# A change to a kernel

A Trainium2 kernel in raw Bass. Each change is traced through the code before it is run; then its result is given, and at the end why.

## The inputs

From the reference program:

~~~python
D_MODEL = 1024
BATCH = 1
SEQ = 512
DEPTH = 2
HEAD_DIM = 64
N_ATTN_HEADS = 8
ATTN_WIDTH = N_ATTN_HEADS * HEAD_DIM
DILATED_PATTERNS = ((128, 1), (512, 4), (2048, 16))
ROPE_THETA = 10000.0
NEG_INF = -1e30
N_DELTA_HEADS = 4
DELTA_DK = 128
DELTA_DV = 128
DELTA_K_WIDTH = N_DELTA_HEADS * DELTA_DK
DELTA_V_WIDTH = N_DELTA_HEADS * DELTA_DV
DELTA_CONV = 4
DELTA_CHUNK = 64
MIX_WIDTH = ATTN_WIDTH + DELTA_V_WIDTH
IN_COLS = 3 * ATTN_WIDTH + 2 * DELTA_K_WIDTH + 2 * DELTA_V_WIDTH + 2 * N_DELTA_HEADS
D_FF = 2816
FFN_CONV = 3
EPS = 1e-6
CHUNK = 64
POOL_WIDTH = D_MODEL // 2
POOL_WINDOWS = (2, 4, 8, 16)
N_POOL_GROUPS = len(POOL_WINDOWS)
POOL_GROUP = POOL_WIDTH // N_POOL_GROUPS
ATTN_WIDTH_2 = D_MODEL - POOL_WIDTH
N_HEADS = ATTN_WIDTH_2 // HEAD_DIM
ROPE_DIM = HEAD_DIM // 4
ROPE_THETA_2 = 500000.0
IDX_HEADS = 8
IDX_DIM = 64
IDX_ROPE_DIM = IDX_DIM // 4
TOPK_MAX = 256
Q_BLOCK = 64
D_FF_2 = 4 * D_MODEL
IN_WIDTH = sum(SPLITS)
def setup_inputs(seed=0):
    out = dict(first_inputs(seed))
    for name, value in second_inputs(seed + 1).items():
        if name != "x":
            out[name + "_2"] = value
    return out
def setup_inputs(seed=0):
    import zlib
    import numpy as np
    out = dict(_drawn_inputs(seed))
    spreads = {}
    factors = {'ffn_conv_b': 3.306,
     'g_pre_mix_2': 3.429,
     'pool_scale_2': 4.934,
     'g_post_mix_2': 4.716,
     'g_pre_ffn_2': 4.478,
     'g_post_ffn_2': 5.022}
    for name, (base, spread) in spreads.items():
        noise = np.random.default_rng([zlib.crc32(name.encode()), seed]).standard_normal(out[name].shape)
        drawn = base * np.exp(spread * noise) if base else spread * noise
        out[name] = __import__('jax').numpy.asarray(drawn.astype(out[name].dtype))
    for name, factor in factors.items():
        out[name] = (out[name] * factor).astype(out[name].dtype)
    return out
~~~

## The kernel

This version passes the check below. Parts that the changes do not touch are left out, as marked.

~~~python
from contextlib import ExitStack
import math
import numpy as np
import concourse.bass as bass
from concourse import mybir
F32 = mybir.dt.float32
F32R = mybir.dt.float32r
I32 = mybir.dt.int32
ALU = mybir.AluOpType
ACT = mybir.ActivationFunctionType
AX_X = mybir.AxisListType.X
P = 128
S = 512
D = 1024
KD = D // P
NT = S // P
LAYERS = 2
EPS = 1e-6
NEG = -1e30
REMOVED = -3e38
H1 = 8
HD = 64
HN = 4
CH = 64
# ... lines 25 to 55 left out
HALVES_IN = 20
def mixer_order():
# ... lines 58 to 67 left out
    for m, step in enumerate(scans[1]):
        out.append(step)
        upto = HALVES_IN * (m + 1) // len(scans[1])
# ... lines 71 to 86 left out
EVENTS = len(EVENT_OF)
def ev_pre(t, k):
    return EVENT_OF["pre", t, k]
# ... lines 90 to 109 left out
    FILL.append(tuple(range(_f, _f + _k)))
    _f += _k
assert _f == 4 * KD
HALVES_AT = {n: [i // 4 for i in steps if i % 4 == 3] for n, steps in enumerate(FILL)}
TWO_PI = (6.28125, 0.0019350051879882812, 2 * math.pi - 6.28125 - 0.0019350051879882812)
# ... lines 115 to 121 stand in the diff
    _o += _w
CONST_W = -(-_o // 16) * 16
CONST_FIRST = CAT["cos1"][0]
PAR1 = [("pre", 8), ("post", 8), ("preff", 8), ("postff", 8), ("dconv", 12 * DCONV), ("dnorm", 1),
# ... lines 126 to 128 left out
    at, o = {}, 0
    for n, w in table:
        at[n] = (o, w)
# ... lines 132 to 136 left out
def constants():
    c = np.zeros((P, CONST_W), np.float32)
    def put(name, v):
        o, w = CAT[name]
        c[:, o:o + w] = v
# ... lines 142 to 144 left out
    put("cos1", np.cos(ang))
    put("sin1", np.sin(ang))
    dist = p[:, None] - (np.arange(S)[None] - (S - P))
    count = ((dist >= 0) & (dist <= 128)).astype(np.float64) + ((dist >= 0) & (dist % 4 == 0)) + ((dist >= 0) & (dist % 16 == 0))
    put("count", np.where(count > 0, np.log(np.maximum(count, 1)), NEG))
    for name, half, rot in (("turn1", 32, 64), ("turn2", 8, 16)):
        m = np.zeros((P, P), np.float32)
# ... lines 152 to 157 left out
        put(name, m)
    put("ident", np.eye(P))
    put("ones", 1.0)
    j, i = p[:, None], p[None]
    same = j // CH == i // CH
# ... lines 163 to 171 stand in the diff
    put("eps", EPS)
    put("one", 1.0)
    put("qscale", -0.5 * math.log(128.0) - math.log(2.0))
    put("kscale", -math.log(2.0))
    put("halfpi", math.pi / 2)
    return c
class Signal:
    def __init__(self, ctx, nc, name, per, credit=0):
        self.sem = ctx.enter_context(nc.semaphore(name))
        self.per, self.credit = per, credit
    def at(self, w, k):
        return self.credit + (LAYERS * self.per[0] if w.b else 0) + w.L * self.per[w.b] + k
class Where:
    def __init__(self, b, L):
        self.b, self.L = b, L
def build(nc, d):
    ctx = ExitStack()
    with ctx:
        def sb(name, shape, dt, c=ctx):
            return c.enter_context(nc.sbuf_tensor(name, shape, dt))
# ... lines 192 to 204 left out
        sq = sb("sq", [P, 2, S], F32)
        piece = sb("piece", [P, 2, S], F32)
        rstd = sb("rstd", [P, S], F32)
        rope2 = sb("rope2", [P, 2, S], F32)
# ... lines 209 to 215 stand in the diff
            hidL1 = sb("hidL1", [P, NJ, S], F32R, share)
        with ExitStack() as share:
            qT1 = sb("qT1", [P, 4, S], F32, share)
            kT1 = sb("kT1", [P, 4, S], F32, share)
            v1 = sb("v1", [P, NT, S], F32, share)
            dq = sb("dq", [P, HN, S], F32, share)
            dk = sb("dk", [P, HN, S], F32, share)
            dv = sb("dv", [P, HN, S], F32, share)
            kdec = sb("kdec", [P, NT, HN, P], F32, share)
            qkT = sb("qkT", [P, NT, HN, P], F32, share)
            zT = sb("zT", [P, HN, S], F32, share)
            eb = [sb(f"eb{i}", [P, HN, P], F32, share) for i in range(2)]
            ab = [sb(f"ab{i}", [P, HN, P], F32, share) for i in range(2)]
            xb = [sb(f"xb{i}", [P, HN, P], F32, share) for i in range(2)]
            xtb = [sb(f"xtb{i}", [P, HN, P], F32, share) for i in range(2)]
            mb = [sb(f"mb{i}", [P, HN, P], F32, share) for i in range(2)]
            vn = sb("vn", [P, HN, P], F32, share)
            state = sb("state", [P, HN, P], F32, share)
            gv = sb("gv", [P, 340], F32, share)
# ... lines 235 to 275 left out
        bank = [ctx.enter_context(nc.psum_tensor(f"bank{i}", [P, S], F32)) for i in range(8)]
        ACC = bank[0:2]
        STAT = bank[2]
        DB = bank[0:3]
        SC = bank[3:5]
        PT, OA, TRO = bank[5:8]
        OSUM, R1, WARM = bank[5], bank[6], bank[4]
        THIRD, FOURTH = bank[5], bank[7]
        MIX = (bank[2], bank[7])
        def cst(name, a=0, b=None):
            o, n = CAT[name]
            return const[:, o + a:o + (n if b is None else b)]
        def prm(w, name, a, b):
            o = (PA2 if w.b else PA1)[name][0]
            return par[:, o + a:o + b]
        def prmd(w, name, i):
# ... lines 292 to 348 left out
        d_free = [signal(f"d_free{b}", len(range(b, EVENTS, 3)), 0) for b in range(3)]
        gr_exp = signal("gr_exp", 4, 0)
        e_in = signal("e_in", 4, 0)
        e_ready = signal("e_ready", 4, 0)
        qdec_ready = signal("qdec_ready", 4, 0)
        xt_ready = signal("xt_ready", 4, 0)
        lt_ready = signal("lt_ready", 20, 0)
# ... lines 356 to 370 left out
        pos_in = ctx.enter_context(nc.semaphore("pos_in"))
        rope_sin_in = ctx.enter_context(nc.semaphore("rope_sin_in"))
        rope_ready = ctx.enter_context(nc.semaphore("rope_ready"))
        stored = ctx.enter_context(nc.semaphore("stored"))
# ... lines 375 to 380 stand in the diff
            return ap.unsqueeze(2).broadcast_to([P, HN, n])
        def over_heads(ap, h=HN):
            return ap.unsqueeze(1).broadcast_to([P, h, ap.shape[-1]])
        def gcol(a, b=None):
            return gv[:, a:a + 16 if b is None else b]
        BA, XA, AX, E1, EBV, SP_, BETA, G_, SM, KDI, KD_, EG, GLB, BG, EA, HB = (
            0, 32, 48, 64, 80, 96, 112, 128, 144, 208, 224, 240, 256, 288, 304, 324)
        def tile4(a, t):
            return gv[:, a + 4 * t:a + 4 * t + 4]
        ao1 = eb[1][:, 0:2, :]
        ATT = ((qT1, kT1, v1, sc1, pt1, ao1, st1, 0, N_ATT1), (qT2, kT2, v2, sc2, pt2, ao2, st2, 4, N_ATT2))
        MN, SUM, RS = 0, 4, 8
        def bias_of(b, i):
            if b == 0:
                return cst("count", S - P * (i + 1), S)
# ... lines 396 to 418 left out
        DSTAT = (bank[5], bank[6], bank[2], bank[0])
# ... lines 420 to 462 left out
        def _(sp):
            sp.dma_start(const[:, 0:CONST_FIRST], d["const"][:, 0:CONST_FIRST]).then_inc(const_in, 16)
            def load(w, src, i2, s):
# ... lines 466 to 468 left out
                sp.dma_start(dst, src).then_inc(loaded[s].sem, 16)
# ... lines 470 to 474 left out
            def halves(w, name, first_unit, p):
                second, j = divmod(p - HALF_OF[w.b][0], 4)
                src = d[name][bass.ds(first_unit + 2 * j, 2), :, 512 * second:512 * second + 512]
# ... lines 478 to 500 left out
            sp.wait_ge(x_ready.sem, x_ready.at(Where(1, LAYERS), 0))
            sp.dma_start(d["out"], x[:, :, :]).then_inc(stored, 16)
            sp.wait_ge(stored, 16)
            for s in range(2):
                sp.wait_ge(loaded[s].sem, loaded[s].at(Where(1, LAYERS), 16))
            sp.wait_ge(par_loaded.sem, par_loaded.at(Where(1, LAYERS), 16))
        @block.gpsimd
        def _(pool):
            for ring in (w_lo, piece_lo):
                pool.nop().then_inc(ring.sem, ring.credit)
            def w_low(w, i2, s):
                pool.wait_ge(w_hi.sem, w_hi.at(w, 2 * i2 + s + 1))
                pool.wait_ge(unit_done.sem, unit_done.at(w, 2 * i2 + s - 1))
                pool.tensor_tensor(wL[:, s, :], raw[:, s, :], wH[:, s, :].bitcast(F32),
                                   ALU.subtract).then_inc(w_lo.sem, 1)
            def next_low(w, i2, s):
                w_low(w, i2 + 1, s)
            def third_low(w, half):
# ... lines 519 to 522 left out
                pool.tensor_tensor(lo, raw[:, 0, :], hi.bitcast(F32), ALU.subtract).then_inc(w_lo.sem, 1)
            def fourth_low(w, half):
                p = FIRST[w.b][half] + 3
                pool.wait_ge(w_hi.sem, w_hi.at(w, p + 1))
                pool.tensor_tensor(wL[:, 1, :], raw[:, 1, :], wH[:, 1, :].bitcast(F32),
                                   ALU.subtract).then_inc(w_lo.sem, 1)
            def low_of(w, p):
                if w.b and p == WPOOL:
                    pool.wait_ge(w_hi.sem, w_hi.at(w, p + 1))
                    pool.tensor_tensor(pwL[:, :], raw[:, p % 2, 0:S], pwH[:, :].bitcast(F32),
                                       ALU.subtract).then_inc(w_lo.sem, 1)
                else:
                    w_low(w, p // 2, p % 2)
            def piece_low(w, n, src, dst, hi, shape=lambda ap: ap):
                pool.wait_ge(piece_hi.sem, piece_hi.at(w, n + 1))
                pool.tensor_tensor(dst, shape(src), hi.bitcast(F32), ALU.subtract).then_inc(piece_lo.sem, 1)
            def layer_params(w):
                pool.wait_ge(par_in.sem, par_in.at(w, 1))
                pool.wait_ge(h_low.sem, h_low.at(w, KD))
                pool.dma_start(par_next[:, :], d["par"][w.L + (w.b * LAYERS + 1)]).then_inc(par_loaded.sem, 16)
                pool.wait_ge(gw_hi.sem, gw_hi.at(w, 1))
# ... lines 544 to 551 stand in the diff
                w_low(Where(0, 0), 0, s)
            for q in range(4):
                pool.wait_ge(x_in[q], 16)
                pool.nop().then_inc(x_ready.sem, 2)
            for L in range(LAYERS):
                w = Where(0, L)
# ... lines 558 to 567 left out
                for kind, a, k in ORDER:
# ... lines 569 to 575 left out
                    if kind == "pre" and k == 4:
                        for t in (2 * a, 2 * a + 1):
                            pool.wait_ge(xt_ready.sem, xt_ready.at(w, t + 1))
                            level(w, t, 1)
                    if kind == "pre" and k in (5, 8, 11, 14):
                        l = (k - 5) // 3 + 1
                        for t in (2 * a, 2 * a + 1):
                            pool.wait_ge(d_done.sem, d_done.at(w, ev_pre(t, k) + 1))
# ... lines 584 to 650 left out
        def _(act):
            for ring in (w_hi, unit_done, *acc_free, sq_used, sc_read, turn_done, ix_used):
                act.nop().then_inc(ring.sem, ring.credit)
            def w_high(w, i2, s):
                act.wait_ge(loaded[s].sem, loaded[s].at(w, 16 * (i2 + 1)))
                act.wait_ge(unit_done.sem, unit_done.at(w, 2 * i2 + s - 1))
                act.activation(wH[:, s, :], raw[:, s, :], ACT.Copy).then_inc(w_hi.sem, 1)
            def high_of(w, p):
                if w.b and p == WPOOL:
                    act.wait_ge(loaded[p % 2].sem, loaded[p % 2].at(w, 16 * (p // 2 + 1)))
                    act.activation(pwH[:, :], raw[:, p % 2, 0:S], ACT.Copy).then_inc(w_hi.sem, 1)
# ... lines 662 to 665 left out
            def third_high(w, half):
                p = FIRST[w.b][half] + 2
                act.wait_ge(loaded[0].sem, loaded[0].at(w, 16 * (p // 2 + 1)))
                act.activation(third_of(w, half)[0], raw[:, 0, :], ACT.Copy).then_inc(w_hi.sem, 1)
            def fourth_high(w, half):
# ... lines 671 to 673 left out
                act.activation(wH[:, 1, :], raw[:, 1, :], ACT.Copy).then_inc(w_hi.sem, 1)
# ... lines 675 to 678 left out
            def piece_high(w, n, src, dst, shape=lambda ap: ap):
                act.wait_ge(piece_ready.sem, piece_ready.at(w, n + 1))
                act.activation(dst, shape(src), ACT.Copy).then_inc(piece_hi.sem, 1)
            def square(w, r, s, src, scale=1.0):
                act.wait_ge(sq_used.sem, sq_used.at(w, r - 1))
                act.activation(sq[:, s, :], src, ACT.Square, scale=scale).then_inc(sq_ready.sem, 1)
# ... lines 685 to 688 left out
            def norm(w, half):
# ... lines 690 to 705 left out
                if half == 0:
                    use_table(EXP)
                    act.activation(par[:, :], par_next[:, :], ACT.Copy).then_inc(par_in.sem, 1)
                    narrow_gates(w)
                act.wait_ge(norm_spread.sem, norm_spread.at(w, half + 1))
                act.activation(rstd[:, :], STAT[:, :], ACT.Copy).then_inc(rstd_ready.sem, 1)
            def narrow_gates(w):
                act.wait_ge(par_in.sem, par_in.at(w, 1))
                act.activation(gwH[:, :], prm(w, "gates", 0, KD * 8), ACT.Copy).then_inc(gw_hi.sem, 1)
            def turn_input(w, j, i2, s, bank_i, scale):
                unit_wait(w, i2, s)
                act.wait_ge(turn_done.sem, turn_done.at(w, j - 1))
                src = THIRD if 2 * i2 + s == 2 else ACC[bank_i]
                act.activation(turn_src(w.b, j), src[:, :], ACT.Copy,
                               scale=scale).then_inc(acc_free[bank_i].sem, 1)
            def attention(w, n):
# ... lines 722 to 729 left out
                if 0 <= m < 32:
# ... lines 731 to 734 left out
                    act.activation(pt[:, m % 2, 0:wd], PT[:, 0:wd], ACT.Copy).then_inc(pt_copied.sem, 1)
# ... lines 736 to 747 left out
            def first_half(w, h):
# ... lines 749 to 753 left out
                act.activation(MT[w.b][:, h, :], half_bank(w.b, h, 0)[:, :], ACT.Copy).then_inc(acc_free[bk].sem, 1)
# ... lines 755 to 787 left out
            for L in range(LAYERS):
# ... lines 789 to 829 left out
                for kind, a, k in ORDER:
# ... lines 831 to 834 left out
                    elif kind == "pieces":
                        act.wait_ge(unit_done.sem, unit_done.at(w, 28))
                        for f in range(4):
                            piece_high(w, N_ATT1 + f, att_piece(0, f), att_place(w, f, hH), heads)
                    elif kind == "hout":
                        first_half(w, a)
                    elif kind == "small":
                        act.wait_ge(kd_in.sem, kd_in.at(w, 1))
                        act.activation(gcol(KD_, KD_ + 16), gcol(KDI, KDI + 16), ACT.Exp)
                        act.activation(gcol(EG, EG + 16), gcol(SM, SM + 16), ACT.Exp)
                        act.activation(gcol(GLB, GLB + 32), gcol(SM + 32, SM + 64), ACT.Exp)
                        act.drain().then_inc(kd_out.sem, 1)
                    elif kind == "pre":
                        for t in (2 * a, 2 * a + 1):
                            e = ev_pre(t, k)
                            free = d_free[e % 3]
                            if k in (0, 4, 5, 8, 11, 14, 17, 21, 22):
                                act.wait_ge(d_done.sem, d_done.at(w, e + 1))
# ... lines 853 to 865 stand in the diff
                                act.activation(dk[:, :, t * P:t * P + P], heads(DB[e % 3][:, :]), ACT.Copy).then_inc(free.sem, 1)
                    elif kind == "scan" and k == 0 and a == 4:
                        use_table(SILU)
                        for h in range(HN):
                            act.wait_ge(acc_free[h % 2].sem, acc_free[h % 2].at(w, 13 + h // 2))
                            act.activation(zT[:, h, :], zT[:, h, :], ACT.Silu).then_inc(z_ready.sem, 1)
                    elif kind == "scan" and k == 2:
                        e = ev_scan(a, 2)
                        act.wait_ge(d_done.sem, d_done.at(w, e + 1))
                        act.activation(dq[:, :, a * CH:a * CH + CH],
                                       DB[e % 3][:, 0:HN * CH].rearrange("p (h c) -> p h c", c=CH),
                                       ACT.Copy).then_inc(d_free[e % 3].sem, 1)
                act.drain()
                use_table(ROOT)
                for h in range(HN):
                    square(w, 16 + h, h % 2, dq[:, h, :])
# ... lines 882 to 884 left out
                act.activation(root[:, 0, :], TRO[:, 0:4 * NT], ACT.Sqrt, bias=cst("eps"),
# ... lines 886 to 925 left out
            for L in range(LAYERS):
# ... lines 927 to 966 left out
                for c in range(FCHUNKS):
# ... lines 968 to 971 left out
                    for k in range(KD):
# ... lines 973 to 975 left out
                        if c == 0:
                            act.activation(mT2[:, k, :], ACC[bk][:, :], ACT.Copy).then_inc(acc_free[bk].sem, 1)
# ... lines 978 to 985 left out
        def _(dve):
            def new_piece(w, n):
                dve.wait_ge(piece_lo.sem, piece_lo.at(w, n - 1))
            def low(w, half, k):
                dve.wait_ge(h_high.sem, h_high.at(w, KD * half + k + 1))
                dve.scalar_tensor_tensor(hL[:, k, :], x[:, k, :], pre_weight(w, half, k), hH[:, k, :].bitcast(F32),
                                         ALU.mult, ALU.subtract).then_inc(h_low.sem, 1)
            def residual(w, half, name, after):
# ... lines 994 to 999 left out
                for k in range(KD):
# ... lines 1001 to 1003 left out
                    dve.tensor_tensor(x[:, k, :], x[:, k, :], m[:, k, :], ALU.add).then_inc(x_ready.sem, 1)
# ... lines 1005 to 1016 left out
            def sum_output(w, half, of_bank=None):
                r0 = SQ_OUT[w.b][half]
                for k in range(KD):
                    if of_bank:
                        of_bank(k)
                    if 1 <= k < KD - 1:
                        dve.wait_ge(sq_ready.sem, sq_ready.at(w, r0 + k + 1))
                        first = sq[:, 0, :] if k == 1 else SQ_SUM[w.b][:, :]
                        dve.tensor_tensor(SQ_SUM[w.b][:, :], first, sq[:, k % 2, :],
                                          ALU.add).then_inc(sq_used.sem, 2 if k == 1 else 1)
                        dve.drain()
                dve.drain().then_inc(sq_summed.sem, 1)
            def add_half(w, h):
# ... lines 1030 to 1035 left out
                dve.tensor_tensor(m[:, h, :], m[:, h, :], half_bank(w.b, h, 1)[:, :],
                                  ALU.add).then_inc(acc_free[bk].sem, 1)
# ... lines 1038 to 1061 left out
            def turn_finish(w, j):
# ... lines 1063 to 1065 left out
                if j < N_ROT[w.b]:
# ... lines 1067 to 1073 left out
                    dve.tensor_tensor(turn_dst(w.b, j), t1, t2, ALU.add).then_inc(turn_done.sem, 1)
# ... lines 1075 to 1106 left out
            def convolve(w, c):
                u = c + 12
                dve.wait_ge(conv_in.sem, conv_in.at(w, c + 1))
                for lag in (1, 2, 3):
                    last = dve.scalar_tensor_tensor(xconv(c)[:, lag:S], ACC[u % 2][:, 0:S - lag],
# ... lines 1112 to 1115 left out
                last.then_inc(acc_free[u % 2].sem, 1)
# ... lines 1117 to 1131 left out
            def delta_gates_end(w):
# ... lines 1133 to 1135 left out
                dve.reciprocal(gcol(BETA, BETA + 16), gcol(EBV, EBV + 16))
                dve.drain()
                dve.tensor_scalar(gcol(HB, HB + 16), gcol(BETA, BETA + 16), 0.5, None, ALU.mult)
                dve.tensor_tensor(gcol(G_, G_ + 16), gcol(SP_, SP_ + 16), gcol(XA, XA + 16), ALU.add)
                dve.drain()
                dve.tensor_tensor(by_head(gcol(G_, G_ + 16)), by_head(gcol(G_, G_ + 16)),
                                  over_heads(gcol(EA, EA + 4)), ALU.mult)
                dve.drain()
                dve.tensor_scalar(gcol(G_, G_ + 16), gcol(G_, G_ + 16), -1.0, None, ALU.mult)
                dve.drain().then_inc(g_ready.sem, 1)
            def delta_small(w):
                dve.wait_ge(d_done.sem, d_done.at(w, 1))
                dve.tensor_copy(gcol(SM, SM + 64), DB[0][:, 0:64]).then_inc(d_free[0].sem, 1)
                dve.drain()
                dve.tensor_tensor(gcol(KDI, KDI + 16), gcol(SM + 16, SM + 32), gcol(SM, SM + 16), ALU.subtract)
                dve.drain().then_inc(kd_in.sem, 1)
                dve.wait_ge(kd_out.sem, kd_out.at(w, 1))
                dve.tensor_tensor(gcol(BG, BG + 16), gcol(BETA, BETA + 16), gcol(EG, EG + 16), ALU.mult)
# ... lines 1154 to 1161 stand in the diff
                    dve.drain()
# ... lines 1163 to 1194 stand in the diff
                if j == 0:
                    dve.wait_ge(d_done.sem, d_done.at(w, e + 1))
                    dve.tensor_tensor(vn[p0:p0 + CH, :, :], dv[p0:p0 + CH, :, t * P:t * P + P],
                                      DB[e % 3][p0:p0 + CH, :].rearrange("p (h c) -> p h c", c=P),
                                      ALU.subtract).then_inc(d_free[e % 3].sem, 1)
                elif j == 1:
                    dve.drain()
                    dve.wait_ge(d_done.sem, d_done.at(w, e + 1))
                    for h in range(HN):
                        a = GLB + 16 * (c % 2) + 4 * t + h
                        dve.scalar_tensor_tensor(state_of(c + 1)[:, h, :], state_of(c)[:, h, :], gv[:, a:a + 1],
                                                 DB[e % 3][:, h * P:h * P + P], ALU.mult, ALU.add)
                    dve.drain().then_inc(d_free[e % 3].sem, 1)
# ... lines 1208 to 1216 left out
            def rope_arguments():
                R, N, T, A = (angles(i) for i in (2, 1, 0, 3))
# ... lines 1219 to 1238 left out
            dve.memset(eb[0][:, 0, :], 1.0).then_inc(warm_in, 1)
# ... lines 1240 to 1242 left out
            for L in range(LAYERS):
# ... lines 1244 to 1247 left out
                for u in range(24):
                    slots = ATT_AT.get(u + 1, ())
                    if 15 <= u < 23:
                        c = u - 15
                        dve.wait_ge(sq_used.sem, sq_used.at(w, 8 + c + 1))
                        dve.tensor_copy(l2_stat(c // 4)[:, c % 4, :, :], heads(STAT[:, :])).then_inc(l2_copied.sem, 1)
# ... lines 1254 to 1299 left out
                def hidden_pair(i, q, banks=ACC):
                    for s in range(2):
# ... lines 1302 to 1306 left out
                        for lag in (1, 2):
                            last = dve.scalar_tensor_tensor(
# ... lines 1309 to 1313 left out
                        last.then_inc(acc_free[s].sem, 1)
# ... lines 1315 to 1326 left out
            def index_score(w, y):
# ... lines 1328 to 1332 left out
                else:
                    dve.scalar_tensor_tensor(score, r, iw[:, i, h:h + 1], score, ALU.mult,
                                             ALU.add).then_inc(ix_used.sem, 1)
# ... lines 1336 to 1368 left out
            def pool_window(w, g):
# ... lines 1370 to 1373 left out
                src = u
                for step in range(g + 1):
# ... lines 1376 to 1379 left out
                    src = dst
                other = sc2[:, (g + 1) % 2, 0:win]
                dve.tensor_tensor(other, src[:, 0:win], cst("icnt", 0, win), ALU.mult)
# ... lines 1383 to 1387 left out
            for L in range(LAYERS):
# ... lines 1389 to 1415 left out
                def hidden(c, i, s, third=False):
                    bk = (33 + s) % 2
                    src = THIRD if third else ACC[bk]
# ... lines 1419 to 1429 left out
                def add_chunk(k):
                    bk = (49 + k) % 2
                    dve.wait_ge(unit_done.sem, unit_done.at(w, 46 + 32 * (FCHUNKS - 1) + 2 * k + 2))
                    dve.tensor_tensor(mT2[:, k, :], mT2[:, k, :], ACC[bk][:, :], ALU.add).then_inc(acc_free[bk].sem, 1)
# ... lines 1434 to 1436 left out
        def _(pe):
# ... lines 1438 to 1441 left out
            ident = cst("ident")
            def unit(w, i2, s, bk, a2, tiles, rhs_hi, rhs_lo, first=True, last=True, pieces=None, w0=0, done=True,
# ... lines 1444 to 1447 left out
                for k in range(tiles):
# ... lines 1449 to 1452 left out
                    for j, (wt, rhs) in enumerate(((wH, rhs_hi(k)), (wL, rhs_hi(k)), (wH, rhs_lo(k)))):
                        mm = pe.matmul((out or ACC[bk])[:, :], wt[:, s, c:c + P], rhs, start=first and k == 0 and j == 0,
# ... lines 1455 to 1462 left out
                mm.then_inc(unit_done.sem, 1)
# ... lines 1464 to 1467 left out
            def token_sums(out, squares, **group):
                for t in range(NT):
                    mm = pe.matmul(out(t), squares[:, t * P:t * P + P], cst("ones", 0, 1), **group)
                return mm
            def add_token_sums(bank_, squares, first, last):
                for t in range(NT):
                    mm = pe.matmul(bank_[:, t:t + 1], squares[:, t * P:t * P + P], cst("ones", 0, 1),
                                   start=first and t == 0, stop=last and t == NT - 1)
                return mm
            def spread_tokens(bank_, inv):
                for t in range(NT):
                    mm = pe.matmul(bank_[:, t * P:t * P + P], inv[:, t:t + 1].broadcast_to([P, P]), ident,
                                   start=True, stop=True)
                return mm
            def first_three(w, i2, banks, a2, half):
# ... lines 1483 to 1500 left out
                for s in (1, 0):
                    for k in range(KD):
# ... lines 1503 to 1506 left out
                        mm = pe.matmul(ACC[banks[s]][:, :], wH[:, s, k * P:k * P + P], hL[:, k, :], start=False,
                                       stop=k == KD - 1)
                    if s:
                        mm.then_inc(second_done.sem, 1)
                    else:
                        mm.then_inc(unit_done.sem, 2)
                for k in range(KD):
                    mm = pe.matmul(THIRD[:, :], third[0][:, k * P:k * P + P], hL[:, k, :], start=False, stop=k == KD - 1)
                mm.then_inc(unit_done.sem, 1)
# ... lines 1516 to 1527 left out
            def l2_sum(w, c):
# ... lines 1529 to 1533 left out
                pe.matmul(STAT[:, :], cst("ones"), sq[:, c % 2, :], start=True, stop=True).then_inc(sq_used.sem, 1)
            def index_logits(w, y):
# ... lines 1536 to 1540 left out
                p0 = h % 2 * HD
                pe.matmul((PT, OA)[y % 2][:, 0:P * (i + 1)], iqT[p0:p0 + HD, h // 2, i * P:i * P + P],
                          ikT[p0:p0 + HD, 0:P * (i + 1)], start=True, stop=True).then_inc(ix_done.sem, 1)
            def turn(w, j):
                src = turn_src(w.b, j)
# ... lines 1546 to 1554 left out
            def narrow(w):
                pe.wait_ge(gw_lo.sem, gw_lo.at(w, 1))
                for k in range(KD):
                    for j, (a, g) in enumerate(((hH, gwH), (hH, gwL), (hL, gwH))):
                        mm = pe.matmul(TRO[0:8, :], g[:, k * 8:k * 8 + 8], a[:, k, :],
                                       start=k == 0 and j == 0, stop=k == KD - 1 and j == 2)
                mm.then_inc(gates_raw.sem, 1)
# ... lines 1562 to 1579 left out
            def half_step(w, h, k, second):
# ... lines 1581 to 1599 left out
                mm = pe.matmul(out[:, :], wH[:, p % 2, c:c + P], low, start=False, stop=k == 3)
                if k == 3:
                    mm.then_inc(unit_done.sem if h % 2 else half_done.sem, 1)
            def gate_step(w, h, k):
# ... lines 1604 to 1611 left out
                mm = pe.matmul(out[:, :], wH[:, u % 2, c:c + P], hL[:, k, :], start=False, stop=k == KD - 1)
                if k == KD - 1:
                    mm.then_inc(unit_done.sem, 1)
            def attention(w, n, fill=()):
# ... lines 1616 to 1638 left out
                if 0 <= m < 32:
# ... lines 1640 to 1643 left out
                    for j in range(i + 1):
                        mm = pe.matmul(OA[:, 0:HD], pt[:, m % 2, j * P:j * P + P],
                                       v[:, j, (2 * f + h) * HD:(2 * f + h) * HD + HD], start=j == 0, stop=j == i)
                    mm.then_inc(pv_done.sem, 1)
                if n >= 4 and n % 2 == 0:
# ... lines 1649 to 1652 left out
                    pe.transpose(TRO[:, p % 4 * P:p % 4 * P + P], ao[:, p % 2, :], ident).then_inc(tro_done.sem, 1)
            def start(w, e, *operands):
                latest = {}
                for x_ in (e - 3, *operands):
                    latest[x_ % 3] = max(latest.get(x_ % 3, x_), x_)
                for b_, x_ in latest.items():
                    if x_ >= 0:
                        pe.wait_ge(d_free[b_].sem, d_free[b_].at(w, x_ // 3 + 1))
                return DB[e % 3]
            def delta_small(w):
# ... lines 1663 to 1667 left out
                pe.matmul(out[:, 0:16], cst("upto"), gcol(G_, G_ + 16), start=True, stop=True)
                for i, name in enumerate(("even", "odd")):
                    pe.matmul(out[i * CH:i * CH + CH, 16:32], cst(name).broadcast_to([P, CH]), gcol(G_, G_ + 16),
                              start=True, stop=True)
                    mm = pe.matmul(out[:, 32 + 16 * i:48 + 16 * i], cst(name).broadcast_to([P, P]),
                                   gcol(G_, G_ + 16), start=True, stop=True)
                mm.then_inc(d_done.sem, 1)
            def delta_pre(w, t, k):
                operands = {5: (4,), 6: (5,), 7: (5,), 18: (17, 16), 21: (20, 18), 22: (19,)}.get(k, ())
                if k in (8, 11, 14, 17):
                    operands = (k - 2,)
                elif k in (9, 12, 15, 10, 13, 16):
                    operands = ((k - 1, k - 2) if k % 3 == 0 else (k - 2, k - 3))
                e = ev_pre(t, k)
# ... lines 1682 to 1721 stand in the diff
                cc = slice(c * CH, c * CH + CH)
                e = ev_scan(c, j)
                old = state_of(c)
                if j == 0:
                    last_state = (ev_scan(c - 1, 1),) if c else ()
                    out = start(w, e, ev_pre(t, 21), ev_pre(t, 22), *last_state)
                    if c == 0:
                        pe.wait_ge(state_zero.sem, state_zero.at(w, 1))
                    for h in range(HN):
                        mm = pe.matmul(out[p0:p0 + CH, h * P:h * P + P], dk[:, h, cc], old[:, h, :],
                                       start=True, stop=True)
                elif j == 1:
                    out = start(w, e, ev_scan(c, 0))
                    for h in range(HN):
                        mm = pe.matmul(out[:, h * P:h * P + P], kdec[p0:p0 + CH, t, h, :], vn[p0:p0 + CH, h, :],
                                       start=True, stop=True)
                else:
                    out = start(w, e, *[ev_scan(c, 0)] * (c == NCH - 1))
                    pe.wait_ge(qdec_ready.sem, qdec_ready.at(w, t + 1))
# ... lines 1741 to 1750 stand in the diff
                for u in range(1, 24):
                    if u > 2:
                        unit(w, u // 2, u % 2, u % 2, u // 2, KD, h_hi, h_lo,
                             after=dict(zip((0, 3, 6), ATT_AT.get(u, ()))))
# ... lines 1755 to 1788 left out
                for h in range(HN):
                    for t in range(NT):
                        mm = pe.matmul(DSTAT[h][:, t * P:t * P + P],
                                       root[:, 1, 4 * t + h:4 * t + h + 1].broadcast_to([P, P]), ident,
                                       start=True, stop=True)
                    mm.then_inc(dn_rstd.sem, 1)
# ... lines 1795 to 1918 left out
~~~

## The check

Each version is built for the chip and then run in the instruction-level simulator with its race detector on. The run must end, and the outputs must be finite and agree with the reference within bounds. A version can fail by a data race, a semaphore race, a deadlock, NaN or inf, wrong values, a read of memory that it has not written, or a refusal by the build. The simulator fills memory that was never written with NaN and refuses most reads of bytes that still belong to an earlier tile.

## Change 1, to the kernel above

~~~diff
--- before.py
+++ after.py
@@ -115,7 +115,7 @@
 PI_BELOW = 3.1415925
 CONST = [("ident", P), ("ones", P), ("invf", 1), ("eps", 1), ("one", 1), ("qscale", 1), ("kscale", 1), ("halfpi", 1),
          ("cos1", S), ("sin1", S), ("count", S), ("turn1", P), ("turn2", P),
-         ("upto", P), ("even", 1), ("odd", 1), ("causal", P), ("level", 6 * P), ("icnt", 16)]
+         ("upto", P), ("even", 1), ("odd", 1), ("causal", CH), ("level", 6 * CH), ("unit", CH), ("icnt", 16)]
 CAT, _o = {}, 0
 for _n, _w in CONST:
     CAT[_n] = (_o, _w)
@@ -163,9 +163,11 @@
     put("upto", same & (j <= i))
     put("even", j // CH == 0)
     put("odd", j // CH == 1)
-    put("causal", np.where(same & (j <= i), 0.0, NEG))
-    put("level", np.concatenate([(i // (2 * b) == j // (2 * b)) & (i // b % 2 == 1) & (j // b % 2 == 0)
+    r, t = np.arange(P)[:, None] % CH, np.arange(CH)[None]
+    put("causal", np.where(r <= t, 0.0, NEG))
+    put("level", np.concatenate([(t // (2 * b) == r // (2 * b)) & (t // b % 2 == 1) & (r // b % 2 == 0)
                                  for b in (1, 2, 4, 8, 16, 32)], axis=1))
+    put("unit", r == t)
     put("icnt", 1.0 / np.arange(1, 17, dtype=np.float32))
     f = (np.float32(500000.0) ** (-np.arange(8, dtype=np.float32) / np.float32(8))).astype(np.float32)
     put("invf", np.where(p % 64 < 16, f[p % 8], 0.0)[:, None])
@@ -209,7 +211,7 @@
         const = sb("const", [P, CONST_W], F32)
         par_next = sb("par_next", [P, PAR_W], F32)
         gwL = sb("gwL", [P, KD * 8], F32R)
-        sb("fill_high", [P, 80], F32)
+        sb("fill_high", [P, 400], F32)
         with ExitStack() as share:
             mT1 = sb("mT1", [P, KD, S], F32, share)
             hidH1 = sb("hidH1", [P, NJ, S], F32R, share)
@@ -375,6 +377,8 @@
         warm_in = ctx.enter_context(nc.semaphore("warm_in"))
         def heads(ap):
             return ap.rearrange("p (h c) -> p h c", c=P)
+        def by_chunk(ap):
+            return ap[:, 0:HN * CH].rearrange("p (h c) -> p h c", c=CH)
         def state_of(c):
             return sq[:, 0, :].rearrange("p (h c) -> p h c", c=P) if c % 2 else state[:, :, :]
         def per_head(ap, n=P):
@@ -544,8 +548,8 @@
                 pool.tensor_tensor(gwL[:, :], prm(w, "gates", 0, KD * 8), gwH[:, :].bitcast(F32),
                                    ALU.subtract).then_inc(gw_lo.sem, 1)
             def level(w, t, l):
-                pool.tensor_tensor(eb[t % 2][:, :, :], ab[t % 2][:, :, :],
-                                   over_heads(cst("level", l * P, l * P + P)), ALU.mult).then_inc(lt_ready.sem, 1)
+                pool.tensor_tensor(eb[t % 2][:, :, 0:CH], ab[t % 2][:, :, 0:CH],
+                                   over_heads(cst("level", l * CH, l * CH + CH)), ALU.mult).then_inc(lt_ready.sem, 1)
             pool.dma_start(posi, d["pos"].partition_broadcast(P)).then_inc(pos_in, 16)
             pool.dma_start(par_next[:, :], d["par"][0]).then_inc(par_loaded.sem, 16)
             for s in range(2):
@@ -853,13 +857,13 @@
                             if k == 0:
                                 act.activation(xtb[t % 2][:, :, :], heads(DB[e % 3][:, :]), ACT.Exp).then_inc(gr_exp.sem, 1)
                                 act.wait_ge(e_in.sem, e_in.at(w, t + 1))
-                                act.activation(eb[t % 2][:, :, :], eb[t % 2][:, :, :], ACT.Exp).then_inc(e_ready.sem, 1)
+                                act.activation(eb[t % 2][:, :, 0:CH], eb[t % 2][:, :, 0:CH], ACT.Exp).then_inc(e_ready.sem, 1)
                             elif k == 4:
-                                act.activation(xb[t % 2][:, :, :], heads(DB[e % 3][:, :]), ACT.Copy).then_inc(free.sem, 1)
+                                act.activation(xb[t % 2][:, :, 0:CH], by_chunk(DB[e % 3]), ACT.Copy).then_inc(free.sem, 1)
                             elif k in (5, 8, 11, 14, 17):
                                 if k == 5 and t < 2:
                                     act.wait_ge(piece_lo.sem, piece_lo.at(w, N_ATT1 + 2))
-                                act.activation(mb[t % 2][:, :, :], heads(DB[e % 3][:, :]), ACT.Copy).then_inc(free.sem, 1)
+                                act.activation(mb[t % 2][:, :, 0:CH], by_chunk(DB[e % 3]), ACT.Copy).then_inc(free.sem, 1)
                             elif k == 21:
                                 act.activation(dv[:, :, t * P:t * P + P], heads(DB[e % 3][:, :]), ACT.Copy).then_inc(free.sem, 1)
                             elif k == 22:
@@ -1154,8 +1158,9 @@
                 dve.drain()
             def delta_pre(w, t, k):
                 e = ev_pre(t, k)
-                psum, free = heads(DB[e % 3][:, :]), d_free[e % 3].sem
-                E, A, X, XT = (r[t % 2][:, :, :] for r in (eb, ab, xb, xtb))
+                full, psum, free = heads(DB[e % 3][:, :]), by_chunk(DB[e % 3]), d_free[e % 3].sem
+                wide, wide_a = eb[t % 2][:, :, :], ab[t % 2][:, :, :]
+                E, A, X, XT = (r[t % 2][:, :, 0:CH] for r in (eb, ab, xb, xtb))
                 if k in (4, 5, 8, 11, 14, 17, 21, 22):
                     return
                 if k > 4 or k == 2:
@@ -1163,32 +1168,37 @@
                 dve.wait_ge(d_done.sem, d_done.at(w, e + 1))
                 if k == 0:
                     dve.wait_ge(gr_exp.sem, gr_exp.at(w, t + 1))
-                    dve.tensor_tensor(E, psum, over_heads(cst("causal")), ALU.add).then_inc(free, 1)
+                    for p0 in (0, CH):
+                        ch = slice(p0, p0 + CH)
+                        last = dve.tensor_tensor(eb[t % 2][ch, :, 0:CH], DB[e % 3][ch, :].rearrange(
+                            "p (h c) -> p h c", c=P)[:, :, ch],
+                            cst("causal")[ch, :].unsqueeze(1).broadcast_to([CH, HN, CH]), ALU.add)
+                    last.then_inc(free, 1)
                     dve.drain()
-                    dve.tensor_tensor(E, E, per_head(tile4(SM, t)), ALU.subtract).then_inc(e_in.sem, 1)
+                    dve.tensor_tensor(E, E, per_head(tile4(SM, t), CH), ALU.subtract).then_inc(e_in.sem, 1)
                 elif k == 1:
                     dve.wait_ge(e_ready.sem, e_ready.at(w, t + 1))
                     dve.tensor_tensor(A, psum, E, ALU.mult).then_inc(free, 1)
                 elif k == 2:
                     dve.tensor_tensor(A, psum, A, ALU.mult).then_inc(free, 1)
                 elif k == 3:
-                    dve.tensor_tensor(qkT[:, t, :, :], psum, E, ALU.mult).then_inc(free, 1)
-                    dve.tensor_tensor(dq[:, :, t * P:t * P + P], dq[:, :, t * P:t * P + P], XT,
+                    dve.tensor_tensor(qkT[:, t, :, 0:CH], psum, E, ALU.mult).then_inc(free, 1)
+                    dve.tensor_tensor(dq[:, :, t * P:t * P + P], dq[:, :, t * P:t * P + P], xtb[t % 2][:, :, :],
                                       ALU.mult).then_inc(qdec_ready.sem, 1)
                     dve.drain()
-                    dve.tensor_tensor(E, A, over_heads(cst("level", 0, P)), ALU.mult)
+                    dve.tensor_tensor(E, A, over_heads(cst("level", 0, CH)), ALU.mult)
                     dve.drain()
-                    dve.tensor_tensor(XT, over_heads(cst("ident")), E, ALU.subtract).then_inc(xt_ready.sem, 1)
+                    dve.tensor_tensor(XT, over_heads(cst("unit")), E, ALU.subtract).then_inc(xt_ready.sem, 1)
                 elif k in (6, 9, 12, 15):
                     dve.tensor_tensor(X, X, psum, ALU.subtract).then_inc(free, 1)
                 elif k in (7, 10, 13, 16, 18):
                     dve.tensor_tensor(XT, XT, psum, ALU.subtract).then_inc(free, 1)
                 elif k == 19:
-                    dve.tensor_tensor(kdec[:, t, :, :], psum, per_head(tile4(KD_, t)), ALU.mult)
-                    dve.tensor_tensor(A, psum, per_head(tile4(BG, t)), ALU.mult)
+                    dve.tensor_tensor(kdec[:, t, :, :], full, per_head(tile4(KD_, t)), ALU.mult)
+                    dve.tensor_tensor(wide_a, full, per_head(tile4(BG, t)), ALU.mult)
                     dve.drain().then_inc(free, 1)
                 elif k == 20:
-                    dve.tensor_tensor(E, psum, per_head(tile4(HB, t)), ALU.mult).then_inc(free, 1)
+                    dve.tensor_tensor(wide, full, per_head(tile4(HB, t)), ALU.mult).then_inc(free, 1)
             def delta_scan(w, c, j):
                 t, p0 = c // 2, c % 2 * CH
                 e = ev_scan(c, j)
@@ -1682,40 +1692,48 @@
                 out = start(w, e, *(ev_pre(t, o) for o in operands))
                 tc = slice(t * P, t * P + P)
                 LT, A, X, XT, M = (r[t % 2] for r in (eb, ab, xb, xtb, mb))
-                two = {}
-                if k == 0:
-                    two = {h: (gv[:, G_ + 4 * t + h:G_ + 4 * t + h + 1].broadcast_to([P, P]), cst("upto")) for h in range(HN)}
-                elif k == 1:
-                    two = {h: (gv[:, BETA + 4 * t + h:BETA + 4 * t + h + 1].broadcast_to([P, P]), ident) for h in range(HN)}
-                elif k == 2:
+                if k == 2:
                     pe.wait_ge(l2_done.sem, l2_done.at(w, 8))
-                    two = {h: (dk[:, h, tc], dk[:, h, tc]) for h in range(HN)}
-                elif k == 3:
-                    two = {h: (dk[:, h, tc], dq[:, h, tc]) for h in range(HN)}
                 elif k == 4:
                     pe.wait_ge(xt_ready.sem, xt_ready.at(w, t + 1))
                 elif k in (5, 8, 11, 14, 17):
                     l = (k - 5) // 3 + 1
                     pe.wait_ge(lt_ready.sem, lt_ready.at(w, 10 * (t // 2) + 2 * (l - 1) + t % 2 + 1))
-                    two = {h: (LT[:, h, :], X[:, h, :]) for h in range(HN)}
-                elif k in (6, 9, 12, 15):
-                    two = {h: (XT[:, h, :], M[:, h, :]) for h in range(HN)}
-                elif k in (7, 10, 13, 16, 18):
-                    two = {h: (M[:, h, :], XT[:, h, :]) for h in range(HN)}
                 elif k == 20:
                     pe.wait_ge(dn_act.sem, dn_act.at(w, 12))
-                elif k == 21:
-                    two = {h: (XT[:, h, :], LT[:, h, :]) for h in range(HN)}
-                elif k == 22:
-                    two = {h: (A[:, h, :], XT[:, h, :]) for h in range(HN)}
                 for h in range(HN):
-                    o = out[:, h * P:h * P + P]
-                    if h in two:
-                        mm = pe.matmul(o, two[h][0], two[h][1], start=True, stop=True)
-                    elif k == 4:
-                        mm = pe.transpose(o, XT[:, h, :], ident)
-                    else:
-                        mm = pe.transpose(o, (dk if k == 19 else dv)[:, h, tc], ident)
+                    wide = out[:, h * P:h * P + P]
+                    if k == 0:
+                        mm = pe.matmul(wide, gv[:, G_ + 4 * t + h:G_ + 4 * t + h + 1].broadcast_to([P, P]), cst("upto"),
+                                       start=True, stop=True)
+                        continue
+                    if k in (19, 20):
+                        mm = pe.transpose(wide, (dk if k == 19 else dv)[:, h, tc], ident)
+                        continue
+                    for p0 in (0, CH):
+                        ch, cols = slice(p0, p0 + CH), slice(t * P + p0, t * P + p0 + CH)
+                        o = out[ch, h * CH:h * CH + CH]
+                        lt, x_, xt, m = (r[ch, h, 0:CH] for r in (LT, X, XT, M))
+                        if k == 4:
+                            two = xt, ident[ch, ch]
+                        elif k == 1:
+                            beta = BETA + 4 * t + h
+                            two = gv[ch, beta:beta + 1].broadcast_to([CH, CH]), ident[ch, ch]
+                        elif k == 2:
+                            two = dk[:, h, cols], dk[:, h, cols]
+                        elif k == 3:
+                            two = dk[:, h, cols], dq[:, h, cols]
+                        elif k in (5, 8, 11, 14, 17):
+                            two = lt, x_
+                        elif k in (6, 9, 12, 15):
+                            two = xt, m
+                        elif k in (7, 10, 13, 16, 18):
+                            two = m, xt
+                        elif k == 21:
+                            o, two = out[ch, h * P:h * P + P], (xt, LT[ch, h, :])
+                        elif k == 22:
+                            o, two = out[:, h * P + p0:h * P + p0 + CH], (A[ch, h, :], xt)
+                        mm = pe.matmul(o, *two, start=True, stop=True)
                 mm.then_inc(d_done.sem, 1)
             def delta_scan(w, c, j):
                 t, p0 = c // 2, c % 2 * CH
@@ -1741,10 +1759,10 @@
                     for h in range(HN):
                         o = out[:, h * CH:h * CH + CH]
                         pe.matmul(o, old[:, h, :], dq[:, h, cc], start=True, stop=False)
-                        mm = pe.matmul(o, vn[p0:p0 + CH, h, :], qkT[p0:p0 + CH, t, h, p0:p0 + CH],
+                        mm = pe.matmul(o, vn[p0:p0 + CH, h, :], qkT[p0:p0 + CH, t, h, 0:CH],
                                        start=False, stop=True)
                 mm.then_inc(d_done.sem, 1)
-            with pe.Fori(0, LAYERS) as L:
+            for L in range(LAYERS):
                 w = Where(0, L)
                 first_three(w, 0, (0, 1), (0, 0), 0)
                 pe.wait_ge(const_rest, 16)
~~~

### Trace

1. The hunks in order.
- `CONST`: "causal" goes from 128 to 64 columns, "level" from 768 to 384, and "unit" (64) is new.
- `constants()`: chunk-local masks from `r` and `t`, plus `put("unit", r == t)`.
- `fill_high`: 80 to 400 columns.
- `by_chunk`: a view of the first 256 columns of a bank as [P, 4, 64].
- Pool `level`: only columns 0:64 of `eb` and `ab`.
- ACT events k=0, 4, 5..17: a 64-wide Exp on `eb` at k=0, 64-wide copies at the others.
- DVE `delta_pre`: 64-wide E, A, X, XT; two adds at k=0; full width kept for k=19 and 20.
- PE `delta_pre`: pairs of 64-row matmuls over `p0 in (0, CH)`. Banks DB = 0..2.
- PE `delta_scan`: `qkT[p0:p0+CH, t, h, 0:CH]`.
- PE loop: `pe.Fori` becomes a Python `range`.

2. Constants. Columns change by -64 - 384 + 64 = -384. `CONST_W` rounds to 16, and 384 is a multiple of 16, so `const` shrinks by exactly 1536 bytes per partition. `fill_high` grows by 320 * 4 = 1280 bytes. The net is 256 bytes less, so space closes. `CONST_FIRST` is the offset of "cos1", ahead of every changed entry. "level" concatenates six (128, 64) arrays into 384 columns; `c[:, o:o + w] = v` accepts that. The names `r` and `t` shadow nothing in the later puts, which use `p` and `f`.

3. Is E at k=0 the right block? PE writes the full row form: out[m, n] = sum over k of g[k] * upto[k, n], 512 columns over four heads. For p0=64, DVE reads `DB[e % 3][64:128, :]`, view columns 64:128 of each head, and writes `eb[64:128, :, 0:64]`. That is the diagonal block. The mask keeps r <= t, matching the old same-chunk j <= i. Operands are one PSUM and one SBUF tensor, both from partition 64, output from partition 64: legal. The subtraction has `per_head(tile4(SM, t), CH)`, shape [P, 4, 64], behind `dve.drain()`.

4. Does `last.then_inc(free, 1)` cover the first add's read? The increment sits on the p0=64 add. PE may next write that bank at e+3 after it. The Trainium skill calls the VectorE queue strict FIFO, and describes a held instruction as starting only when every earlier Vector instruction has finished. The second add's PSUM and output start quadrant is 2, the first's 0, so by that model the second is held and its completion follows the first's. On the chip the read is covered. Whether the detector credits this is less plain: other pairs, such as k=19, use `dve.drain().then_inc(free, 1)`. Some risk stays.

5. Event k=1: lhsT `gv[ch, beta:beta+1].broadcast_to([CH, CH])`, rhs `ident[ch, ch]`. For h=3, p0=64 the output is `out[64:128, 192:256]`, value beta[n]. DVE reads `by_chunk(DB)`: 128 partitions, columns 0:256, all written by eight matmuls. Events k=2 and 3 contract over 128 partitions with 64 columns of `dk`, giving M=64 at output partition 0 or 64. No unwritten byte is read.

6. Event k=3: `qkT[:, t, :, 0:CH]` is written. The scan reads `qkT[p0:p0 + CH, t, h, 0:CH]`, contraction from partition p0, as does `vn[p0:p0 + CH, h, :]`. The row start agrees and the 64 columns exist. The full `xtb` read for `dq` uses all 128 columns, which ACT wrote at k=0 through `heads(DB...)` full width. The later XT write stands behind a drain. XT = unit - E is the local identity minus level 0.

7. Inversion, k=4 to 18. k=4 is `matmul(xt, ident[ch, ch])`, which is xt transposed; ACT copies `by_chunk` into `xb[..., 0:CH]`. k=5: lt^T x into `mb[..., 0:CH]`. k=6: xt^T m, subtracted from X. k=7: m^T xt, subtracted from XT. The middle trip, l=3 at k=11, reads level columns 192:256, and the last, l=5 at k=17, reads 320:384, inside the 384. The old operands were block diagonal, so per-block products agree. `lt_ready` counts do not change: one increment per `level` call.

8. Events k=19 and 20 write full width: `wide_a` and `wide` cover all of `ab` and `eb`. k=21 then reads `LT[ch, h, :]` (128 columns) and xt, output `out[ch, h * P:h * P + P]`, M=64, N=128: all 512 columns over both halves. ACT copies the full bank to `dv`. Operands (20, 18) are still waited for. No stale half of `eb` is read.

9. Event k=22: `out[:, h * P + p0:h * P + p0 + CH]`, lhsT `A[ch, h, :]` with K=64, M=128, rhs xt with N=64. Column n of chunk p0 takes only rows of that chunk, as the block-diagonal XT gave. Bytes are disjoint and each is written with `start=True`. That flag clears bits, not data, and nothing accumulates afterwards, so values hold.

10. Can those two matmuls collide? Row tile 0..63 and row tile 64..127 both write all four quadrants of one bank, issued back to back. The Trainium skill's PSUM page says two TensorE writes from different row tiles into one bank and quadrant can raise a collision on silicon. This is a real hardware hazard. In the printed check the detector would have to model concurrency inside one engine's queue; the matmuls start and complete in program order, and their bytes are disjoint. For k=1, 4..18 and 21 the halves go to different quadrants, so only k=22 has it. It is a possible failure, not a certain one.

11. PE loop. With Python L, `at()` is integer arithmetic: `w.L * per + k`. Trip 0 and trip 1 give the values the register form gave, and the other engines' printed loops already use `range(LAYERS)`. Each event keeps one `mm.then_inc(d_done.sem, 1)`: the `continue` paths set `mm` for k=0, 19 and 20, and the last inner matmul sets it otherwise. DVE and ACT between them still free every event once, k=0 included since only `last` increments.

12. Weighing. Values, shapes, counts and space close. The riskiest new access is the k=22 pair of row tiles into one bank, followed by the undrained first add at k=0. On the chip the latter closes on the held-instruction order; the former rests on disjoint columns and in-order matmul completion, which does not remove the chip hazard. A pass is the more likely forecast, with a data race or bank conflict as the alternative.

Verdict before the run: it passes the check (chance of passing: 62 in 100).

### Result

The version failed with a data race.

~~~text
PsumBankConflict: PSUM bank conflict (core 0): PE WRITE(bank0) and the earlier PE WRITE(bank0) both use PSUM bank 0, partitions 0-31, and nothing orders them: the earlier instruction is PE instruction #1340 and engine PE is only synchronized with PE instructions through #1323. PSUM collision: two Tensor Engine matmuls from different row tiles (stationary operands at SBUF partitions 0 and 64, tiling mode 64x128) write the same PSUM bank quadrant (partitions 0-127 and 0-127) without ordering. The PE array runs different row tiles of one tiling mode concurrently; on trn2 this is NRT error 1004 (PSUM_COLLISION) at 4 or more fp32 columns per matmul and silently wrong sums at 1-2 columns.
Prior Instruction I-11583 :  PE Matmult wait:S[d_free0]>=15 out=[dt.float32@bank0_set:[[512, 128], [1, 64]]] in=[dt.float32@xtb0_set:[[512, 64], [1, 64]], dt.float32@ab0_set:[[512, 64], [1, 128]]] start_tensor_calc=True stop_tensor_calc=True tile_size=(64, 128) tile_position=(0, 0) 
Current Instruction I-11584 :  PE Matmult out=[dt.float32@bank0_set+64:[[512, 128], [1, 64]]] in=[dt.float32@xtb0_set+32768:[[512, 64], [1, 64]], dt.float32@ab0_set+32768:[[512, 64], [1, 128]]] start_tensor_calc=True stop_tensor_calc=True tile_size=(64, 128) tile_position=(64, 0) 
~~~

## Trying a fix

Step 10 found this: I-11583 and I-11584 are its k=22 pair, reading `xtb0` and `ab0` from partitions 0 and 64, writing bank 0, with PE synchronized only through #1323. A repair can supply a completion wait between the two row tiles; no other printed new pair shares quadrants.

~~~diff
--- before.py
+++ after.py
@@ -351,4 +351,5 @@
         d_free = [signal(f"d_free{b}", len(range(b, EVENTS, 3)), 0) for b in range(3)]
         gr_exp = signal("gr_exp", 4, 0)
+        upper_rows = signal("upper_rows", 4, 0)
         e_in = signal("e_in", 4, 0)
         e_ready = signal("e_ready", 4, 0)
@@ -1702,5 +1703,13 @@
                 elif k == 20:
                     pe.wait_ge(dn_act.sem, dn_act.at(w, 12))
-                for h in range(HN):
+                elif k == 22:
+                    for p0 in (0, CH):
+                        if p0:
+                            mm.then_inc(upper_rows.sem, 1)
+                            pe.wait_ge(upper_rows.sem, upper_rows.at(w, t + 1))
+                        for h in range(HN):
+                            mm = pe.matmul(out[:, h * P + p0:h * P + p0 + CH], A[p0:p0 + CH, h, :],
+                                           XT[p0:p0 + CH, h, 0:CH], start=True, stop=True)
+                for h in range(0 if k == 22 else HN):
                     wide = out[:, h * P:h * P + P]
                     if k == 0:
@@ -1732,6 +1741,4 @@
                         elif k == 21:
                             o, two = out[ch, h * P:h * P + P], (xt, LT[ch, h, :])
-                        elif k == 22:
-                            o, two = out[:, h * P + p0:h * P + p0 + CH], (A[ch, h, :], xt)
                         mm = pe.matmul(o, *two, start=True, stop=True)
                 mm.then_inc(d_done.sem, 1)
~~~

All four heads of rows 0 to 63 finish before rows 64 to 127 start, because PE waits for the increment on the fourth matmul. Each k=22 event adds one count, four per layer, so `at(w, t + 1)` fits if t runs in order, as `gr_exp` suggests. `d_done` keeps one increment. The new risks are one more semaphore and a later fault in the unseen scan or second layer; products and layouts agree, so a pass is likely. Chance of passing: 85 in 100.

The patched version passed the check.

The run confirms that a completion wait between the row tiles clears the conflict and that nothing else fails; the patched version was not run on a chip. The patch cures the fault and keeps the 64-row split, giving up only the overlap of the two halves at k=22. The count rests on the order of t, which left-out lines set. "the unseen scan" is wrong: PE's `delta_scan` is printed whole, and so are DVE's branches for `j == 0` and `j == 1`; the lines that set the order of the scan events are left out.

## Why change 1 failed

The deciding rule is in the message and on the PSUM page that step 10 cites: two TensorE writes from different row tiles of one tiling mode must not go unordered into one bank and quadrant. Disjoint columns do not help. Before the change, `A[:, h, :]` made one 128-row tile per head, so event k=22 had no second row tile. The fault is one of the chip too: the page measured error 1004 at four or more columns, and these matmuls write 64 (not run on a chip).

The trace in hindsight. Step 10 found the exact pair and then talked it down: "the matmuls start and complete in program order, and their bytes are disjoint". In-order start and completion does not exclude overlap, and the detector does look inside one queue. The Trainium skill's TensorE page says that different row tiles run concurrently, starting about 4 ns apart.

"A possible failure, not a certain one" was too weak, and step 12 repeated it. Step 9's "so values hold" covered arithmetic only.

Step 4's doubt, one increment after two adds at k=0, is unchanged in the patched version, which passed. The simulator therefore did not object. The held-instruction model cited there supports it on the chip, which was not run.

To carry over. To carry over, where two matmuls use different row tiles of one tiling mode, as when a contraction is split over rows, check that their outputs lie in different PSUM banks or quadrants, or are ordered by a completion wait or an explicit drain. Disjoint columns and program order on TensorE do not satisfy the rule.
